# A change to a kernel

A Trainium2 kernel in raw Bass. Each change is traced through the code before it is run; then its result is given, and at the end why.

## The inputs

From the reference program:

~~~python
D_MODEL = 1024
BATCH = 1
SEQ = 1024
DEPTH = 2
DEC_BATCH = 8
DEC_SEQ = 8
PAST_LEN = 8192
PAGE_SIZE = 128
N_EVEN = (DEPTH + 1) // 2
N_ODD = DEPTH // 2
HEAD_DIM = 64
SB_HEADS = 8
SB_WIDTH = SB_HEADS * HEAD_DIM
SB_BLOCK = 128
SSM_WIDTH = D_MODEL // 2
SSM_GROUP = 16
SSM_GROUPS = SSM_WIDTH // SSM_GROUP
SSM_STATE = 64
DIL_PATTERNS = ((128, 1), (512, 4), (2048, 16))
DIL_HEADS = 4
DIL_WIDTH = DIL_HEADS * HEAD_DIM
DIL_BLOCK = 128
ML_HEADS = 4
ML_HEAD_DIM = 128
ML_WIDTH = ML_HEADS * ML_HEAD_DIM
ML_CHUNK = 64
D_FF = 4 * D_MODEL
ROPE_THETA = 10000.0
LN_EPS = 1e-5
DN_ALPHA = (2 * DEPTH) ** 0.25
DN_BETA = (8 * DEPTH) ** -0.25
EVEN_IN = 3 * SB_WIDTH + SSM_WIDTH
EVEN_OUT = SB_WIDTH + SSM_WIDTH
ODD_IN = 3 * len(DIL_PATTERNS) * DIL_WIDTH + 4 * ML_WIDTH + 2 * ML_HEADS
ODD_OUT = DIL_WIDTH + ML_WIDTH
kernel_name = "hybrid_sb_s5_dilated_mlstm_step"
~~~

The reference program's inputs, by name, type and shape:

~~~text
x_prompt: float32 [1, 1024, 1024]
x_sample: float32 [8, 8, 1024]
cache_sb_kv: float32 [1, 640, 128, 2, 8, 64]
state_ssm: float32 [1, 8, 2, 32, 64]
cache_dil0_kv: float32 [1, 8, 128, 2, 4, 64]
cache_dil1_kv: float32 [1, 8, 512, 2, 4, 64]
cache_dil2_kv: float32 [1, 8, 2048, 2, 4, 64]
state_mlstm_c: float32 [1, 8, 4, 128, 128]
state_mlstm_n: float32 [1, 8, 4, 128]
state_mlstm_m: float32 [1, 8, 4]
page_table: int32 [8, 64]
w_in_even: float32 [1, 1024, 2048]
w_out_even: float32 [1, 1024, 1024]
sb_bias: float32 [1, 8]
ssm_lambda_re: float32 [1, 32, 64]
ssm_lambda_im: float32 [1, 32, 64]
ssm_log_dt: float32 [1, 32]
ssm_b_re: float32 [1, 32, 64, 16]
ssm_b_im: float32 [1, 32, 64, 16]
ssm_c_re: float32 [1, 32, 16, 64]
ssm_c_im: float32 [1, 32, 16, 64]
ssm_d: float32 [1, 32, 16]
ssm_w_glu: float32 [1, 512, 512]
w_in_odd: float32 [1, 1024, 4360]
w_out_odd: float32 [1, 768, 1024]
mlstm_b_if: float32 [1, 2, 4]
ln_mix_g: float32 [2, 1024]
ln_mix_b: float32 [2, 1024]
ln_ffn_g: float32 [2, 1024]
ln_ffn_b: float32 [2, 1024]
ffn_w1: float32 [2, 1024, 4096]
ffn_w2: float32 [2, 4096, 1024]
~~~

## The kernel

This version passes the check below. Parts that the changes do not touch are left out, as marked.

~~~python
from contextlib import ExitStack
import numpy as np
import concourse.bass as bass
import concourse.mybir as mybir
F32 = mybir.dt.float32
I32 = mybir.dt.int32
F32R = mybir.dt.float32r
ALU = mybir.AluOpType
ACT = mybir.ActivationFunctionType
AX = mybir.AxisListType
P = 128
SEQ = 1024
DB, DS = 8, 8
# ... lines 14 to 93 left out
def turn_and_project(K, T, xH, xL, qT_at, uT_at, I, space):
    nc, io = K.nc, K.io
    w_in = io["w_in_even"][0].rearrange("(k p) n -> p k n", p=P)
    RING, PIECES, NB = 4, 4, 6
    PK = KD // PIECES
    with ExitStack() as ctx:
# ... lines 100 to 108 left out
        banks = [ctx.enter_context(nc.psum_tensor(f"pe_b{i}", [P, 512], F32)) for i in range(NB)]
# ... lines 110 to 152 left out
        def copy(eng, which, run, split_tile, split_weights):
# ... lines 154 to 157 left out
            for i, u in enumerate(units):
# ... lines 159 to 166 left out
                if kind == "T" and SLABS[s][1] is T["uT"]:
                    run(by_chunk(T["uT"], 2 * SLABS[s][2] + f)[:, :, n0 // DS:(n0 + nn) // DS],
                        banks[i % NB][:, 0:nn].rearrange("p (k t) -> p t k", t=DS))
                elif kind == "T":
                    run(SLABS[s][1][:, 2 * SLABS[s][2] + f, n0:n0 + nn], banks[i % NB][:, 0:nn])
                elif kind == "v":
                    col = HALF * SLABS[s][2]
                    run(T["v"][0:rows_of(f), f, col:col + HALF], banks[i % NB][0:rows_of(f), 0:HALF])
                else:
                    if f >= 2:
                        eng.wait_ge(kn_stored[f % 2], 16 * (f // 2))
                    run(kn[0:rows_of(f), f % 2, :], banks[i % NB][0:rows_of(f), :])
        with nc.Block() as block:
# ... lines 180 to 243 left out
            def _(pe):
# ... lines 245 to 254 left out
                for i, u in enumerate(units):
# ... lines 256 to 262 left out
                    if i >= NB:
                        pe.wait_ge(copied[i % 2], (i - NB) // 2 + 1)
                    if kind == "kn":
# ... lines 266 to 269 left out
                        for c in range(4):
                            mm = pe.transpose(banks[i % NB][0:r, c * P:(c + 1) * P], T["kT"][:, c, f * P:f * P + r], K.ident[:, :])
                    else:
                        for k in range(KD):
# ... lines 274 to 278 left out
                            for n, (p, q) in enumerate(((0, 0), (0, 1), (1, 0))):
                                mm = pe.matmul(banks[i % NB][:, 0:nn], a[p], b[q], start=(k == 0 and n == 0), stop=(k == KD - 1 and n == 2))
                    mm.then_inc(done, 1)
STEPS = NPAGES // 2
# ... lines 283 to 287 left out
NSTEP = DB // 2 * STEPS
# ... lines 289 to 327 left out
                sp.dma_start(half, self.cache[bass.ds(page, 1), :, :, :]).then_inc(self.kv_loaded[g % SLOTS][b], 16)
PIECE = 3
AHEAD = 2
def prompt_blocks():
    blocks = []
    for c in range(SBH // 2):
        for qb in (7, 0, 6, 1, 5, 2, 4, 3):
            n = qb + 1
            parts = (n + PIECE - 1) // PIECE
            hi = n
            for i in range(parts):
                lo = hi - (hi + parts - i - 1) // (parts - i)
                blocks.append((c, qb, lo, hi))
                hi = lo
    return blocks
def stick_both(K, T, I, factors):
    nc, io = K.nc, K.io
    blocks = prompt_blocks()
    NB, NU, CH = len(blocks), 2 * len(blocks), PIECE * P
    with ExitStack() as ctx:
        sb = lambda name, shape, dt=F32: ctx.enter_context(nc.sbuf_tensor("ss_" + name, shape, dt))
        more = sb("kv", [P, LOOSE, 4, 2 * HW])
        I.kv = [K.x[:, 0:4, :], K.x[:, 4:8, :]] + [more[:, i] for i in range(LOOSE)]
        kv, kv_loaded, bias, mask, hmask, sel = I.kv, I.kv_loaded, I.bias, I.mask, I.hmask, I.sel
        kT = sb("kT", [P, 4, 2, 2, PAIRS, 2])
        z, l, left = sb("z", [P, 2 * PAGE]), sb("l", [P, 2 * PAGE + 1]), sb("left", [P, 2, 2 * PAGE + 1])
        w, wT = sb("w", [P, 2, PAIRS, 2]), sb("wT", [P, 2 * PAGE])
        qbd = sb("qbd", [P, DB, 4, QUAD])
        hidden, seen = sb("hidden", [P, CH]), sb("seen", [P, CH])
        pbias, pless = sb("pbias", [P, SBH]), sb("pless", [P, SBH])
        less, none, carry0 = sb("less", [P, 1]), sb("none", [P, 1]), sb("carry0", [P, 4])
        zn, ln_ = sb("zn", [P, 4, NSMP]), sb("ln", [P, 4, NSMP])
        newacc, om = sb("newacc", [P, 4, P]), sb("om", [P, 2, P])
        pair = om[:, 0, :]
        pwT, pl, pz = sb("pwT", [P, 4, CH]), sb("pl", [P, 3, CH + 1]), sb("pz", [P, 2, CH])
        wnT = pwT[0:NSMP, 2:4, :].rearrange("p a b -> p (a b)")[:, 0:4 * P].rearrange("p (a b) -> p a b", a=4)
        turn_b = [ctx.enter_context(nc.psum_tensor(f"ss_tk{i}", [P, 4, P], F32)) for i in range(3)]
        zw = ctx.enter_context(nc.psum_tensor("ss_zw", [P, 512], F32))
        zb, wb = zw[:, 0:2 * PAGE], zw[:, 2 * PAGE:4 * PAGE]
        ob = ctx.enter_context(nc.psum_tensor("ss_ob", [P, 512], F32))
        zp = [ctx.enter_context(nc.psum_tensor(f"ss_zp{hh}", [P, 512], F32)) for hh in range(2)]
        to = ctx.enter_context(nc.psum_tensor("ss_to", [P, 512], F32))
        op = to[:, CH:CH + P]
        S = {n: K.sem("ss_" + n) for n in (
            "set", "qbd", "zn", "dve", "wn", "wnt", "wntc", "pvn", "newacc", "k_turned", "logits",
            "share", "kept", "summed", "weights", "w_turned", "wT_ready", "pv_done", "om", "sel", "out", "znc", "nkept", "nsh")}
        k_copied = [K.sem("ss_kca"), K.sem("ss_kcv")]
        p_loaded, p_logits, p_left, p_read, p_summed, p_carried, p_weights, p_turned, p_out, p_kept, p_set, p_seen, p_masks = (
            K.sem("sp_" + n) for n in ("ld", "lg", "left", "read", "sum", "car", "w", "trn", "out", "kept", "set", "seen", "masks"))
        p_copied = [K.sem("sp_tca"), K.sem("sp_tcv")]
        moved = [K.sem("sp_mva"), K.sem("sp_mvv")]
        QBD = 1 + 4
        END = STEPS - 1
        width = lambda u: P * (blocks[u // 2][3] - blocks[u // 2][2])
        first = lambda k: blocks[k][3] == blocks[k][1] + 1
        tick = lambda g: g + AHEAD
        copier = lambda u: int(first(u // 2))
        copies = lambda which, u: sum(copier(n) == which for n in range(u + 1))
        with nc.Block() as block:
            @block.sync
            def _(sp):
                sp.dma_start(pbias[:, :], io["sb_bias"][0].partition_broadcast(P)).then_inc(p_loaded, 16)
                sp.dma_start(hidden[:, CH - P:CH], io["c_strict"]).then_inc(p_loaded, 16)
                for g in range(NSTEP):
                    if g >= SLOTS:
                        sp.wait_ge(S["pv_done"], g - SLOTS + 1)
                    I.pages(sp, g)
            @block.tensor
            def _(pe):
                def turn_keys(g, j):
                    m = 4 * g + j
                    if m >= 3:
                        pe.wait_ge(k_copied[(m - 3) % 2], (m - 3) // 2 + 1)
                    if j % 2 == 0:
                        pe.wait_ge(kv_loaded[g % SLOTS][j // 2], 32 * (g // SLOTS + 1))
                    for c in range(4):
                        mm = pe.transpose(turn_b[m % 3][:, c, :], kv[g % SLOTS][:, j, c * P:(c + 1) * P], K.ident[:, :])
                    mm.then_inc(S["k_turned"], 1)
                def scores(g):
                    for which in range(2):
                        pe.wait_ge(k_copied[which], 2 * g + 2)
                    if g == 0:
                        pe.wait_ge(S["znc"], 1)
                    if g >= STEPS and g % STEPS == 1:
                        pe.wait_ge(S["out"], g // STEPS)
                    for b in range(2):
                        for c in range(4):
                            lo = QUAD * c
                            mm = pe.matmul(zb[lo:lo + QUAD, :], qbd[:, 2 * (g // STEPS) + b, c, :],
                                           kT[:, c, b, :, :, :], start=(b == 0), stop=(b == 1))
                    mm.then_inc(S["logits"], 1)
                def turn_weights(g):
                    pe.wait_ge(S["weights"], g + 1)
                    for r in range(2):
                        mm = pe.transpose(wb[:, r * P:(r + 1) * P], w[:, r, :, :].rearrange("p q a -> p (q a)"), K.ident[:, :])
                    mm.then_inc(S["w_turned"], 1)
                def values(g):
                    s = g % STEPS
                    pe.wait_ge(S["wT_ready"], g + 1)
                    if s == 0 and g == 0:
                        pe.wait_ge(S["newacc"], 1)
                    elif s == 0:
                        pe.wait_ge(S["om"], g // STEPS)
                    for r in range(2):
                        for b in range(2):
                            for c in range(4):
                                lo = QUAD * c
                                mm = pe.matmul(ob[lo:lo + QUAD, b * P:(b + 1) * P], wT[:, r * P + lo:r * P + lo + QUAD],
                                               kv[g % SLOTS][:, 2 * b + r, HW + c * P:HW + (c + 1) * P],
                                               start=(s == 0 and r == 0 and b == 0), stop=(s == END and r == 1 and b == 1),
                                               skip_group_check=True)
                    mm.then_inc(S["pv_done"], 1)
                def gather(i):
                    pe.wait_ge(S["om"], i + 1)
                    flat = sel[:, :, :].rearrange("p a b -> p (a b)")
                    for n, part in enumerate((om[:, 0, :], om[:, 1, :], newacc[:, i, :])):
                        mm = pe.matmul(wb[:, 0:8 * DS], part, flat, start=(n == 0), stop=(n == 2))
                    mm.then_inc(S["sel"], 1)
                def prompt_scores(k):
                    c, qb, b0, b1 = blocks[k]
                    n = (b1 - b0) * P
                    if k >= 1:
                        pe.wait_ge(p_read, 2 * k)
                    for hh in range(2):
                        lo = HD * hh
                        mm = pe.matmul(zp[hh][:, 0:n], K.xT[lo:lo + HD, c, qb * P:(qb + 1) * P],
                                       T["kT"][lo:lo + HD, c, b0 * P:b1 * P], start=True, stop=True)
                    mm.then_inc(p_logits, 1)
                def prompt_turn(u):
                    k = u // 2
                    pe.wait_ge(p_weights, u + 1)
                    if u == 0:
                        pe.wait_ge(p_masks, 1)
                    if u >= 1:
                        pe.wait_ge(p_copied[copier(u - 1)], copies(copier(u - 1), u - 1))
                    if k >= 2:
                        pe.wait_ge(p_kept, k - 1)
                    for n in range(0, width(u), P):
                        mm = pe.transpose(to[:, n:n + P], pz[:, u % 2, n:n + P], K.ident[:, :])
                    mm.then_inc(p_turned, 1)
                def prompt_values(k):
                    c, qb, b0, b1 = blocks[k]
                    for which in range(2):
                        pe.wait_ge(p_copied[which], copies(which, min(2 * k + 3, NU - 1)))
                    if k >= 1:
                        pe.wait_ge(p_kept, k)
                    for i in range(b1 - b0):
                        for hh in range(2):
                            lo, h = HD * hh, 2 * c + hh
                            mm = pe.matmul(op[lo:lo + HD, :], T["v"][:, b0 + i, h * HD:(h + 1) * HD],
                                           pwT[:, (2 * k + hh) % 4, i * P:(i + 1) * P], start=(i == 0), stop=(i == b1 - b0 - 1))
                    mm.then_inc(p_out, 1)
                def turn_new():
                    pe.wait_ge(S["wn"], 1)
                    for bp in range(4):
                        mm = pe.transpose(ob[0:NSMP, bp * P:(bp + 1) * P], zn[:, bp, :], K.ident[:, :])
                    mm.then_inc(S["wnt"], 1)
                def values_new():
                    pe.wait_ge(S["wntc"], 1)
                    for bp in range(4):
                        for c in range(4):
                            lo = QUAD * c
                            mm = pe.matmul(ob[lo:lo + QUAD, bp * P:(bp + 1) * P], wnT[:, bp, lo:lo + QUAD],
                                           T["v"][0:NSMP, TT - 1, c * P:(c + 1) * P], start=True, stop=True)
                    mm.then_inc(S["pvn"], 1)
                pe.wait_ge(moved[1], 1)
                prompt_scores(0)
                pe.wait_ge(S["qbd"], QBD)
                for bp in range(4):
                    for b in range(2):
                        for c in range(4):
                            lo = QUAD * c
                            mm = pe.matmul(zb[lo:lo + QUAD, bp * NSMP:(bp + 1) * NSMP], qbd[:, 2 * bp + b, c, :],
                                           T["kT"][:, c, SEQ:NT], start=(b == 0), stop=(b == 1))
                mm.then_inc(S["zn"], 1)
                pe.wait_ge(p_loaded, 32)
                pe.transpose(to[:, 0:P], hidden[:, CH - P:CH], K.ident[:, :]).then_inc(p_seen, 1)
                pe.wait_ge(moved[0], 2)
                pe.wait_ge(moved[1], 2)
                for g in range(NSTEP + 1):
                    t = tick(g)
                    if g < NSTEP:
                        turn_keys(g, 0)
                        turn_keys(g, 1)
                    if t - 2 < NU:
                        prompt_turn(t - 2)
                    if g < NSTEP:
                        turn_keys(g, 2)
                        turn_keys(g, 3)
                    if g >= 1:
                        turn_weights(g - 1)
                    if t % 2 == 0 and t // 2 < NB:
                        prompt_scores(t // 2)
                    if t % 2 == 1 and 0 <= (t - 5) // 2 < NB:
# ... lines 522 to 532 stand in the diff
                gather(DB // 2 - 1)
            @block.vector
            def _(v):
                step = Chain(v, S["dve"])
                flat = lambda t: t.rearrange("p a b -> p (a b)")
                def copy_keys(g, j):
                    v.wait_ge(S["k_turned"], 4 * g + j + 1)
                    if g >= 1:
                        v.wait_ge(S["logits"], g)
                    v.tensor_copy(kT[:, :, j // 2, :, :, j % 2],
                                  turn_b[(4 * g + j) % 3][:, :, :].rearrange("p c (q a) -> p c a q", a=2)).then_inc(k_copied[1], 1)
                def left_before(g):
                    v.wait_ge(S["kept"], g + 1)
                    before = left[:, (g - 1) % 2, 0:1] if g % STEPS else carry0[:, g // STEPS:g // STEPS + 1]
                    v.tensor_tensor_scan(left[:, g % 2, ::-1], l[:, ::-1], none[:, 0:1].to_broadcast([P, 2 * PAGE + 1]),
                                         before, ALU.mult, ALU.add).then_inc(S["summed"], 1)
                    v.wait_ge(S["summed"], g + 1)
                def weigh(g):
                    v.wait_ge(S["share"], g + 1)
                    if g >= 1:
                        v.wait_ge(S["w_turned"], g)
                    v.tensor_tensor(w[:, :, :, :], z[:, :].rearrange("p (a q r) -> p r q a", a=2, r=2),
                                    left[:, g % 2, 1:2 * PAGE + 1].rearrange("p (a q r) -> p r q a", a=2, r=2), ALU.mult).then_inc(S["weights"], 1)
                def take_outputs(i):
                    v.wait_ge(S["pv_done"], STEPS * (i + 1))
                    if i >= 1:
                        v.wait_ge(S["sel"], i)
                    v.tensor_tensor(om[:, :, :], ob[:, 0:2 * P].rearrange("p (a b) -> p a b", a=2), hmask[:, :, :], ALU.mult).then_inc(S["om"], 1)
                def keep_outputs(i):
                    v.wait_ge(S["sel"], i + 1)
                    v.tensor_copy(K.xT[:, 0:4, SEQ + i * (2 * DS):SEQ + (i + 1) * (2 * DS)],
                                  wb[:, 0:8 * DS].rearrange("p (a b) -> p a b", a=4)).then_inc(S["out"], 1)
                def prompt_left(u):
                    n, i = width(u), u % 3
                    v.wait_ge(p_left, u + 1)
                    own = pl[:, i, CH - n:CH][:, ::-1]
                    if first(u // 2):
                        v.tensor_tensor_scan(own, own, hidden[:, CH - n:CH][:, ::-1], 1.0, ALU.mult, ALU.max).then_inc(p_summed, 1)
                    else:
                        v.wait_ge(p_carried, u - 1)
                        v.tensor_tensor_scan(own, own, none[:, 0:1].to_broadcast([P, n]), pl[:, i, CH:CH + 1],
                                             ALU.mult, ALU.add).then_inc(p_summed, 1)
                def prompt_copy(u):
                    k, n = u // 2, width(u)
                    v.wait_ge(p_turned, u + 1)
                    if k >= 2:
                        v.wait_ge(p_out, k - 1)
                    v.tensor_tensor(pwT[:, u % 4, 0:n], to[:, 0:n], seen[:, CH - n:CH], ALU.mult).then_inc(p_copied[1], 1)
                def prompt_keep(k):
                    c, qb, b0, b1 = blocks[k]
                    home = K.xT[:, c, qb * P:(qb + 1) * P]
                    v.wait_ge(p_out, k + 1)
                    if first(k):
                        v.tensor_copy(home, op).then_inc(p_kept, 1)
                    else:
                        v.wait_ge(p_kept, k)
                        v.tensor_tensor(home, home, op, ALU.add).then_inc(p_kept, 1)
                v.tensor_copy(K.xT[:, 0, :], T["qT"][:, 0, :]).then_inc(moved[1], 1)
                v.wait_ge(S["qbd"], 1)
                for hh in range(2):
                    lo = HD * hh
                    for b in range(2):
                        at = 2 * DS * b + DS * hh
                        v.tensor_copy(qbd[lo:lo + HD, b::2, :, at:at + DS],
                                      T["qT"][lo:lo + HD, :, SEQ:NT].rearrange("p c (b s) -> p b c s", b=DB)[:, b::2, :, :]).then_inc(S["qbd"], 1)
                v.memset(none[:, :], 0.0).then_inc(S["set"], 1)
                v.memset(l[:, 2 * PAGE:2 * PAGE + 1], 1.0).then_inc(S["set"], 1)
                v.wait_ge(p_loaded, 32)
                v.tensor_scalar(pless[:, :], pbias[:, :], -1.0, None, ALU.mult).then_inc(p_set, 1)
                v.wait_ge(I.loaded, 16 * I.LOADS)
                v.tensor_scalar(less[:, :], bias[:, :], -1.0, None, ALU.mult).then_inc(S["set"], 1)
                v.tensor_copy(K.xT[:, 2, :], T["qT"][:, 2, :]).then_inc(moved[1], 1)
                v.memset(hidden[:, 0:CH - P], 0.0).then_inc(p_set, 1)
                v.memset(seen[:, 0:CH - P], 1.0).then_inc(p_set, 1)
                v.wait_ge(moved[0], 2)
                v.wait_ge(moved[1], 2)
                v.memset(pl[:, :, CH:CH + 1], 1.0).then_inc(p_set, 1)
                v.wait_ge(S["zn"], 1)
                v.tensor_tensor(flat(zn[:, :, :]), zb, flat(mask[:, 1]), ALU.add).then_inc(S["znc"], 1)
                step(v.tensor_tensor(pair, hmask[:, 0, :], hmask[:, 1, :], ALU.add))
# ... lines 613 to 628 left out
                for g in range(NSTEP + 1):
# ... lines 630 to 637 left out
                    if g > STEPS and g < NSTEP and g % STEPS == 1:
# ... lines 639 to 642 left out
                    if g < NSTEP:
# ... lines 644 to 646 left out
                    if g < NSTEP:
# ... lines 648 to 651 left out
                    if g > STEPS and g < NSTEP and g % STEPS == 1:
# ... lines 653 to 657 left out
                    if t % 2 == 1 and 0 <= (t - 5) // 2 < NB:
# ... lines 659 to 663 left out
            def _(p):
# ... lines 665 to 676 left out
                for g in range(NSTEP + 1):
# ... lines 678 to 683 left out
            def _(a):
# ... lines 685 to 699 left out
                def copy_weights(g):
# ... lines 701 to 703 left out
                    a.activation(wT[:, :], wb, ACT.Copy).then_inc(S["wT_ready"], 1)
# ... lines 705 to 737 left out
                for g in range(NSTEP + 1):
# ... lines 739 to 744 left out
                    if g < NSTEP:
# ... lines 746 to 748 left out
                    if g < NSTEP:
# ... lines 750 to 793 left out
        self.K, self.I = K, I
# ... lines 795 to 945 left out
        S = {n: K.sem("s5_" + n) for n in ("h0ld", "cld", "padz", "kz", "caz", "own", "wr", "wi",
                                           "cturn", "cS", "hturn", "h0", "wturn", "bT", "kd", "KT", "xd", "xc", "cat", "ca",
                                           "tapped", "rin", "pin", "scan", "pback", "Hset", "Hn", "yd", "yc", "lastr", "fin", "fturn", "osem", "sto")}
# ... lines 949 to 1274 left out
def project_and_norm(K, tag, weights, kt, residual, gain, bias, high_part, low, ahead, given=None, high_w=None):
    nc, io = K.nc, K.io
    LAG = 2
    with ExitStack() as ctx:
# ... lines 1279 to 1291 left out
        with nc.Block() as block:
# ... lines 1293 to 1309 left out
            def _(pe):
# ... lines 1311 to 1342 left out
                def early(u):
# ... lines 1344 to 1346 left out
                    unit_of_up(pe, out_b[(u + 2) % 4], u, ahead.high, ahead.low, high_part, low).then_inc(ahead.early, 1)
                for t in range(TT + LAG):
# ... lines 1349 to 1352 left out
                    if t == TT - 1:
                        pe.wait_ge(ahead.low_set, 1)
                        early(0)
                        early(1)
                    if t == TT:
                        early(2)
                early(3)
# ... lines 1360 to 1475 left out
def feed_forward(K, tag, layer, xH, xL, first_w1, gain, bias, rows, ahead=None):
# ... lines 1477 to 1482 left out
    with ExitStack() as ctx:
# ... lines 1484 to 1527 left out
        with nc.Block() as block:
# ... lines 1529 to 1645 left out
            def _(a):
# ... lines 1647 to 1657 left out
                def body(i, c):
# ... lines 1659 to 1662 left out
                    for u in range(UP + 1):
                        if u < UP:
                            nn = THIRDS[u // KF][1]
                            if first(i, c) and u < EARLY_UNITS:
                                a.wait_ge(first_w1.early, u + 1)
# ... lines 1668 to 1972 left out
def dilated_both(K, G, g, weights, ahead):
# ... lines 1974 to 1980 left out
    before = [tile_tokens(g - 1, t).start >= tile_step(g - 1) for t in range(NTL)]
    with ExitStack() as ctx:
# ... lines 1983 to 2019 left out
        with nc.Block() as block:
# ... lines 2021 to 2037 left out
            def _(pe):
# ... lines 2039 to 2068 left out
                def scores(u):
                    lo_k = low_key(u)
                    if u >= 1:
                        pe.wait_ge(z_ready, u)
                    for h in range(DILH):
                        lo = HD * (h % 2)
                        mm = pe.matmul(z_b[:, slot(h), lo_k:], pqkT[lo:lo + HD, h // 2, u * P:(u + 1) * P],
                                       pqkT[lo:lo + HD, 2 + h // 2, (u - 1) * P + lo_k:(u + 1) * P], start=True, stop=True)
                    mm.then_inc(logits, 1)
# ... lines 2078 to 2100 left out
                for t in range(TT + 1):
                    if t < NTL:
                        scores(t)
# ... lines 2104 to 2253 left out
def last_prompt_and_rows(K, G, weights, next_weights, first_keys):
# ... lines 2255 to 2262 left out
    with ExitStack() as ctx:
# ... lines 2264 to 2280 left out
        gs, before, end_m, ends, one, m_out, wo = (row(n, [MH, NSMP]) for n in ("gs", "bf", "em", "ends", "one", "mo", "wo"))
# ... lines 2282 to 2289 left out
        with nc.Block() as block:
# ... lines 2291 to 2310 left out
            def _(pe):
                def scores(u):
                    lo_k = low_key(u)
                    if u >= 1:
                        pe.wait_ge(z_ready, u)
                    for h in range(DILH):
                        lo = HD * (h % 2)
                        mm = pe.matmul(z_b[:, slot(h), lo_k:], qkT[lo:lo + HD, h // 2, u * P:(u + 1) * P],
                                       qkT[lo:lo + HD, 2 + h // 2, (u - 1) * P + lo_k:(u + 1) * P], start=True, stop=True)
                    mm.then_inc(logits, 1)
# ... lines 2321 to 2367 left out
                for t in range(NTL + 3):
                    if t < NTL:
                        scores(t)
# ... lines 2371 to 2638 left out
def mlstm_project(K, G, first_slab):
# ... lines 2640 to 2659 left out
    early = min(i for i, u in enumerate(units) if u[1] == "kn")
    keys_done = max(i for i, u in enumerate(units) if u[1] == "k") + 1
    NB = 4
# ... lines 2663 to 2671 left out
    with ExitStack() as ctx:
# ... lines 2673 to 2675 left out
        banks = [ctx.enter_context(nc.psum_tensor(f"mp_b{i}", [P, 512], F32)) for i in range(NB)]
# ... lines 2677 to 2717 left out
        with nc.Block() as block:
# ... lines 2719 to 2762 left out
            def _(pe):
                def unit(i):
# ... lines 2765 to 2767 left out
                    if i >= NB:
                        pe.wait_ge(copied, i - NB + 1)
                    b = banks[i % NB]
# ... lines 2771 to 2787 left out
                def scores(g):
                    qk = G["qks"][g]
                    if g >= 1:
                        pe.wait_ge(lse_out, g)
                        pe.wait_ge(masked, g)
                        pe.wait_ge(probs, g)
                    for h in range(DILH):
                        lo = HD * (h % 2)
                        pe.matmul(n_b[h % 2][:, h // 2, :], qk[lo:lo + HD, h // 2, :], qk[lo:lo + HD, 2 + h // 2, :], start=True, stop=True)
                    pe.wait_ge(red, DB * (g + 1))
                    for h in range(DILH):
                        mm = pe.transpose(c_b[:, slot(h), :], s_[:, g % 2, :, :, h].rearrange("p b i -> p (b i)"), K.ident[:, :])
                    mm.then_inc(raw, 1)
# ... lines 2801 to 2840 left out
                for i in range(len(units)):
# ... lines 2842 to 2844 left out
                    if i in scores_at:
                        scores(scores_at.index(i))
# ... lines 2847 to 2854 left out
            def _(a):
                load_exp_and_ln(nc)
                def copy(i):
                    s, kind, f, n = units[i]
                    b, r = banks[i % NB], rows_of(f) if n is None else P
# ... lines 2860 to 2929 left out
                for i in range(len(units)):
                    if i == early:
# ... lines 2932 to 3005 left out
def mlstm_states(K, G, ahead):
# ... lines 3007 to 3009 left out
    NU = len(units)
    W, L, RING = MD + 1, TT - 1, 4
    STEPS = NU + 5
# ... lines 3013 to 3017 left out
    with ExitStack() as ctx:
# ... lines 3019 to 3033 left out
        bank = lambda name, shape: ctx.enter_context(nc.psum_tensor(name, shape, F32))
# ... lines 3035 to 3050 left out
        with nc.Block() as block:
# ... lines 3052 to 3092 left out
            def _(pe):
                def scores(u):
                    c, h = units[u]
                    t = slice(c * P, (c + 1) * P)
                    if u >= 1:
                        pe.wait_ge(pr, u)
                    pe.matmul(s_b[:, 0, :], mkT[:, h, t], mqT[:, h, t], start=True, stop=True).then_inc(sc, 1)
# ... lines 3100 to 3168 left out
                for s in range(STEPS):
                    if s < NU:
                        scores(s)
# ... lines 3172 to 3496 left out
class FirstChunk(Ahead):
    def __init__(self, K, layer):
# ... lines 3499 to 3503 left out
        self.high_set, self.low_set, self.early = K.sem(f"w1h_{layer}"), K.sem(f"w1l_{layer}"), K.sem(f"w1e_{layer}")
# ... lines 3505 to 3599 left out
~~~

## The check

Each version is built for the chip and then run in the instruction-level simulator with its race detector on. The run must end, and the outputs must be finite and agree with the reference within bounds. A version can fail by a data race, a semaphore race, a deadlock, NaN or inf, wrong values, a read of memory that it has not written, or a refusal by the build. The simulator fills memory that was never written with NaN and refuses most reads of bytes that still belong to an earlier tile. The race detector takes semaphore waits and drains, with what follows from them, as order. Queue order serves between TensorE's matmuls and transposes, except in the row-tile case below; on another engine it does not order a compute instruction's write after an earlier compute instruction's read, whatever the distance. It also counts as data races, when nothing orders them, two engines on one PSUM bank and 32-partition quadrant, reads included; two matmuls from different row tiles of one tiling mode into one bank and quadrant; and two Pool instructions in which different Q7 cores both read or both write the same 16 partitions, the cores being counted from each operand's start partition. A wait on an engine's compute instruction covers its earlier compute instructions. Most reads of SBUF or PSUM bytes last written under another tensor's name are refused, padding included.

## Change 1, to the kernel above

~~~diff
--- before.py
+++ after.py
@@ -522,11 +522,14 @@
                         prompt_values((t - 5) // 2)
                     if g == 0:
                         turn_new()
+                    early = t % 2 == 0 and t // 2 < NB and g < NSTEP
+                    if early:
+                        scores(g)
                     if g >= 1:
                         values(g - 1)
                     if g > STEPS and g < NSTEP and g % STEPS == 1:
                         gather(g // STEPS - 1)
-                    if g < NSTEP:
+                    if g < NSTEP and not early:
                         scores(g)
                     if g == 0:
                         values_new()
~~~

### Trace

1. The diff has one hunk, in the TensorE loop of `stick_both`. It adds `early = t % 2 == 0 and t // 2 < NB and g < NSTEP`. When `early` holds, `scores(g)` is issued before `values(g - 1)`, and the old call is guarded with `not early`. Touched: `zb` (columns 0:256 of bank `zw`), `qbd`, `kT`, and the semaphores `k_copied`, `znc`, `out`, `logits`. No new buffer, shape or increment appears.

2. Which trips move? `PAST_LEN / PAGE_SIZE` is 64 pages, so `STEPS` = 32 and `NSTEP` = 4·32 = 128. `prompt_blocks` gives, for qb 7,0,6,1,5,2,4,3, parts 3,1,3,1,2,1,2,2 = 15, times 4 chunks: `NB` = 60. With `t = g + 2`, `early` holds for even g from 0 to 116. At g = 0 there is no `values(-1)`, so the order is unchanged. At g = 2 the queue is now `turn_weights(1)`, `prompt_scores(2)`, `scores(2)`, `values(1)`. At g = 118, t // 2 = 60 and the old order returns. Exactly one `scores` call runs per g below 128, so the `logits` counts stay right.

3. Can the earlier `scores(g)` deadlock? It waits `k_copied[which] >= 2 * g + 2`. The four `turn_keys(g, j)` are already queued, and `copy_keys` on VectorE waits `S["logits"] >= g`, that is `scores(g - 1)`. `take_outputs(i)` waits `pv_done` of 32(i+1), posted by `values(31)` at g = 32 for i = 0; `scores(32)` now stands ahead of it. VectorE reaches that take-out only under a condition on g = 33, so the keys of step 32 precede it. No printed cycle.

4. Is the gathered result in `wb` overwritten or its reading disturbed? `gather` runs where g % 32 == 1, and `scores` then waits `S["out"]`. Those g are odd, so none moves; at g = 34 the `out` wait of g = 33 is already behind.

5. Is `zb` still being read for step g-1? `turn_weights(g - 1)` waits `weights >= g`; `weigh(g - 1)` waits `share`, which follows the making of `z` from the logits. That wait still precedes `scores(g)`. The overwrite of `zb` itself is covered.

6. Who else uses bank `zw`? `zb, wb = zw[:, 0:2 * PAGE], zw[:, 2 * PAGE:4 * PAGE]`: 512 fp32 columns, one 2 KiB bank. At g = 2, `turn_weights(1)` writes `wb` and posts `w_turned`. ScalarE then reads it on all partitions: `a.activation(wT[:, :], wb, ACT.Copy).then_inc(S["wT_ready"], 1)`. Before the change, `values(1)` waited `wT_ready >= 2` ahead of `scores(2)`, so the read had finished. Now `scores(2)` stands in front of that wait.

7. Does another wait order that read? `k_copied[1]`, `out` and `logits` are no completion of `copy_weights(1)`. `k_copied[0] >= 6` would cover it only if ScalarE placed `copy_weights(1)` before its copy of key tile (2, 2). That copy loop is left out. The printed `turn_keys(g, 3)` waits for key copy (g, 0), and it precedes `turn_weights(g - 1)` on TensorE, so copy (g, 0) must come before `copy_weights(g - 1)`. For copy (g, 2), TensorE turns it before the weights, and the matching order on ScalarE would put it before the weights copy too; then the count 6 is met with the `wb` read still outstanding.

8. Does `prompt_scores` help? At g = 2 it waits `p_read >= 4`, reads of units 0 to 3, from a block whose scores were issued at g = 0. Nothing printed ties this to `copy_weights(1)`. It comes before `scores(2)`.

9. Is a different column range enough? The Trainium skill's PSUM page states that a TensorE write and a ScalarE read collide on the same bank and 32-partition quadrant even at disjoint columns. `scores` writes `zb[lo:lo + QUAD, :]` for four c, and the `wb` read spans all partitions, so quadrants coincide.

10. Could the values be harmed otherwise? `start=True` in `scores` clears written-bits of the bank, but the `wb` transposes do not accumulate and ScalarE does not consult the bits; `ob` is another bank.

11. The collision in steps 6 to 9 stands first: the wait that kept TensorE off `zw` during ScalarE's copy now comes after the new write. The unseen ScalarE order is the only thing that could close it. The forecast is a PSUM bank race, from g = 2.

Verdict before the run: it fails with a data race (chance of passing: 21 in 100).

### Result

The version failed with a data race.

~~~text
PsumBankConflict: PSUM bank conflict (core 0): PE WRITE(ss_zw) and the earlier Activation READ(ss_zw) both use PSUM bank 3, partitions 0-31, and nothing orders them: the earlier instruction is Activation instruction #106 and engine PE is only synchronized with Activation instructions through #105.
Prior Instruction I-20566 : ACT Activation wait:S[ss_pv_done]>=1 out=[dt.float32@ss_wT_set:[[256, 128], [1, 256]]] in=[dt.float32@ss_zw_set+256:[[512, 128], [1, 256]], 0, 1, 0] func=ActivationFunctionType.Copy  update:S[ss_wT_ready]++1
Current Instruction I-9538 :  PE Matmult wait:S[ss_kcv]>=6 out=[dt.float32@ss_zw_set:[[512, 32], [1, 256]]] in=[dt.float32@ss_kT_set:[[2048, 128], [1, 256]], dt.float32@ss_qbd_set:[[1024, 128], [1, 32]]] start_tensor_calc=True stop_tensor_calc=False tile_size=(128, 32) tile_position=(0, 0) 
~~~

## Trying a fix

Steps 6 and 7 found it: `Activation instruction #106`, `copy_weights(1)`, reads `ss_zw` columns from 256, while `scores(2)` waits only `ss_kcv` of 6 and knows Activation through #105. The early call needs its own `wT_ready` wait, count `g`.

~~~diff
--- before.py
+++ after.py
@@ -525,4 +525,6 @@
                     early = t % 2 == 0 and t // 2 < NB and g < NSTEP
                     if early:
+                        if g >= 1:
+                            pe.wait_ge(S["wT_ready"], g)
                         scores(g)
                     if g >= 1:
~~~

`copy_weights(g - 1)` posts count `g`, so the bank read ends before `scores(g)` writes; `values(g - 1)` then repeats a satisfied wait. For g = 2 the copy needs `pv_done` of 1, already posted by `values(0)`, so no cycle appears. Waits reach TensorE in the old order. The remaining risk is an unprinted reader of `logits` that relied on the preceding values matmuls; the printed ones use `pv_done`. Chance of passing: 92 in 100.

The patched version passed the check.

The pass confirms that the added wait cures the fault, and the code still issues `scores(g)` ahead of `values(g - 1)`; the patched version was not run on a chip. Given up is the overlap of `scores(g)` with the weights copy. "waits only `ss_kcv` of 6" is false: `scores(2)` waits for 6 on both `k_copied` semaphores. Nor do the printed `logits` waiters "use `pv_done`": `copy_keys` waits on `logits`. Naming `copy_weights(1)` rests on left-out lines.

## Why change 1 failed

The deciding rule is in the Trainium skill's PSUM page: a TensorE write and a ScalarE read in one bank and quadrant collide even at disjoint columns, giving an error and mostly wrong reads. Before the change, `pe.wait_ge(S["wT_ready"], g + 1)` inside `values` kept them apart. A chip would be harmed where the two overlap in time (not run).

The trace in hindsight. The forecast was right, by the true cause: step 6, with step 9's bank rule, decided it. Recounted, 60 blocks, g up to 116, and the count 6 hold.

Step 8 is false in one place: "reads of units 0 to 3, from a block whose scores were issued at g = 0". Those units are blocks 0 and 1; block 0's scores are issued before the loop, and only block 1's at g = 0. The conclusion stands.

Step 7 guessed the left-out order of ScalarE's copies; "only synchronized with Activation instructions through #105" settles that the waits do not cover the copy. Steps 3 and 5 also lean on left-out lines; the patched version's pass settles, for the simulator, that the early call with the added wait neither deadlocks nor spoils `zb`. That wait also covers ScalarE's earlier instructions, so step 5's claim for the call without it is not tested.

To carry over. When a matmul is moved ahead of another call on TensorE, list the waits inside the call it overtakes, and check whether one of them kept another engine's access apart from it: a conflicting access to the same bytes, or any access to the same PSUM bank and quadrant, even at other columns.
